# Two-layer backbone with attention, gated convolution and 32 routed experts

A Trainium2 kernel in Tile, and a series of changes to it. Each change is traced through the code, then its result is given.

The kernel carries 512 tokens of width 1024 through an attention layer and a gated-convolution layer, each followed by a 32-expert feed-forward stage, and then a final norm. Weights stream through `raw` tiles in the five-slot pool `rawp`; ScalarE and VectorE split many of them into high and low parts in `whp` and `wlp`, and TensorE accumulates the products in the PSUM tiles `pa` and `pb`. Most modulation columns in `ada` come from generators that Python steps between other work, so the order in which the code writes tiles is fixed when the kernel is traced. In `experts`, tokens are gathered by one-hot matrices, passed through `up`, `mid` and `down`, and most results are added into the DRAM tensor `acc` by `scatter`. Semaphores and slots are derived from the traced reads and writes, so what remains to check includes that each read has a writer and each slot can come free.

## The inputs

The reference program's inputs, by name, type and shape:

~~~text
x: float32 [1, 512, 1024]
c: float32 [1, 1024]
ctx: float32 [1, 256, 1024]
c_ctx: float32 [1024]
w_ada: float32 [2, 1024, 6144]
b_ada: float32 [2, 6144]
g_norm1: float32 [2, 1024]
g_norm2: float32 [2, 1024]
g_final: float32 [1024]
w_in_even: float32 [1, 1024, 1792]
attn_sink: float32 [1, 8]
g_sgu: float32 [1, 512]
w_spatial: float32 [1, 8, 128, 128]
b_spatial: float32 [1, 8, 128]
w_out_even: float32 [1, 1024, 1024]
w_in_odd: float32 [1, 1024, 3072]
conv_w: float32 [1, 3, 1024]
w_out_odd: float32 [1, 1024, 1024]
w_router_group: float32 [2, 1024, 4]
b_router_group: float32 [2, 4]
w_router_expert: float32 [2, 1024, 32]
b_router_expert: float32 [2, 32]
w_gate: float32 [2, 32, 1024, 512]
w_up: float32 [2, 32, 1024, 512]
w_down: float32 [2, 32, 512, 1024]
~~~

## The kernel

This version passes the check below. Parts that the changes do not touch are left out, as marked.

~~~python
from contextlib import ExitStack
import numpy as np
import concourse.bass as bass
import concourse.tile as tile
from concourse import mybir
from concourse._compat import with_exitstack
F32 = mybir.dt.float32
F32R = mybir.dt.float32r
BF16 = mybir.dt.bfloat16
I32 = mybir.dt.int32
AF = mybir.ActivationFunctionType
OP = mybir.AluOpType
AX = mybir.AxisListType
ET = mybir.EngineType
PSUM = bass.MemoryType.PSUM
DRAM = bass.MemoryType.DRAM
D = 1024
S = 512
NB = 4
NE = 32
EPS = 1e-6
FIX = 1
TOP = 3
GAP = [4] * 9
SLOTS = [0]
for _j in range(TOP):
    _s = 1 + TOP + sum(GAP[:_j])
    SLOTS += list(range(_s, _s + GAP[_j])) + [1 + _j]
SLOTS += list(range(1 + TOP + sum(GAP[:TOP]), 32))
CAP = [2 if r < FIX + TOP else 1 for r in SLOTS]
PILED = [CAP[i] == 1 and i < 30 and i % 3 == 0 and i < 16 for i in range(32)]
SPLIT = [c == 1 and r < 31 for c, r in zip(CAP, SLOTS)]
_C = {}
_off = 0
for _n, _w in (("ident", 128), ("sum2", 64), ("dup", 128), ("io1", 128), ("io32", 32), ("io32h", 32), ("io4h", 4), ("rank", 32), ("kbrow", 32),
               ("cap", 32), ("c64", 8), ("tok", 4), ("blk", 4), ("kbcol", 1), ("iop", 1), ("one", 1), ("tri", 128), ("mprev", 128), ("mnext", 128),
               ("cos", 256), ("sin", 256)):
    _C[_n] = (_off, _w)
    _off += _w
NCST = _off
NKEEP = _C["tri"][0]
def _constants():
    c = np.zeros((128, NCST), np.float32)
    def put(name, v):
        o, w = _C[name]
        c[:, o:o + w] = v
# ... lines 47 to 63 left out
    put("io4h", f[:, :4] - 100)
    put("rank", np.array(SLOTS)[None, :])
    e = np.arange(32)
    kb = 31 - e + np.where(e < FIX, (FIX - e) * 65536, 0)
    put("kbrow", kb[None, :])
    put("kbcol", np.tile(kb, 4)[:, None])
    put("cap", 64.0 * np.array(CAP)[None, :])
    put("c64", 64.0 * f[:, :8])
    put("tok", tok)
# ... lines 73 to 77 left out
def backbone_kernel(ctx: ExitStack, tc: tile.TileContext, a, out):
    nc = tc.nc
    V, A, T, G, SP = nc.vector, nc.scalar, nc.tensor, nc.gpsimd, nc.sync
    cp = ctx.enter_context(tc.tile_pool(name="cp", bufs=1))
    bigp = ctx.enter_context(tc.tile_pool(name="bigp", bufs=5))
    rawp = ctx.enter_context(tc.tile_pool(name="rawp", bufs=5))
    whp = ctx.enter_context(tc.tile_pool(name="whp", bufs=4))
    wlp = ctx.enter_context(tc.tile_pool(name="wlp", bufs=4))
    psum = {}
    def banks(es, na, nb):
        psum["A"] = es.enter_context(tc.tile_pool(name="psA", bufs=na, space=PSUM, reuse_waits="tile"))
        psum["B"] = es.enter_context(tc.tile_pool(name="psB", bufs=nb, space=PSUM, reuse_waits="tile"))
    drp = ctx.enter_context(tc.tile_pool(name="drp", bufs=2, space=DRAM))
    def pool(name, bufs):
        return tc.tile_pool(name=name, bufs=bufs, reuse_waits="tile")
    def big():
        t = bigp.tile([128, 4096], F32, name="big")
        return t
    def bigr():
        t = bigp.tile([128, 4096], F32R, name="big")
        return t
    def bankA():
        t = psum["A"].tile([128, 1024], F32, name="pa")
        return t
    def bankB():
        t = psum["B"].tile([128, 512], F32, name="pb")
        return t
    def bank(tag, bufs):
        t = psum["B"].tile([128, 512], F32, name=tag, bufs=bufs)
        return t
    def raw(src):
        t = rawp.tile([128, 2048], F32, name="raw")
        SP.dma_start(t, src)
        return t
    def loaded(w):
        return w[0] if isinstance(w, tuple) else raw(w)
    def split(src):
        h = whp.tile([128, 1024], F32R, name="wh")
        l = wlp.tile([128, 1024], F32R, name="wl")
        A.activation(h, src, AF.Copy)
        V.tensor_tensor(l, src, h.bitcast(F32), OP.subtract)
        return h, l
    def splits(src):
        t = raw(src)
        return [split(t[:, :1024]), split(t[:, 1024:])]
    cT = cp.tile([128, 8, 2], F32)
    SP.dma_start(cT, a["cT"])
    par = cp.tile([128, 160], F32)
    SP.dma_start(par, a["par"])
    first = [raw(a["wada"][0, 0, 0]), raw(a["wada"][0, 0, 1])]
    cst = cp.tile([128, NKEEP], F32)
    SP.dma_start(cst[:, 0:128], a["cst"][:, 0:128])
    xb = big()
    for b in range(NB):
        SP.dma_start(xb[:, b * 1024:(b + 1) * 1024], a["x"][b * 128:(b + 1) * 128, :])
    def C(n):
        o, w = _C[n]
        return cst[:, o:o + w]
# ... lines 136 to 142 left out
    csil = cp.tile([128, 8, 2], F32)
    A.activation(csil, cT, AF.Silu)
    cs4 = cp.tile([128, 8, 4], F32R)
    A.activation(cs4[:, :, 0:2], csil, AF.Copy)
    V.tensor_tensor(cs4[:, :, 2:4], csil, cs4[:, :, 0:2].bitcast(F32), OP.subtract)
    csel = cp.tile([128, 8, 2, 2], F32)
# ... lines 149 to 151 left out
    ada = cp.tile([128, 2, 6, 8], F32)
    mh = cp.tile([128, 4], F32)
    V.memset(mh, -0.5)
    onesb = cp.tile([128, 128], BF16)
    V.memset(onesb, 1.0)
    trib = cp.tile([128, 128], BF16)
    brow = cp.tile([128, 80], F32)
    wrt = cp.tile([128, 2, 8, 36], F32)
    junk = cp.tile([128, 1024], BF16)
    def colsum(l, s, acc, bk):
        pc = bk()
        for k in range(8):
            T.matmul(pc[:, k:k + 1], lhsT=acc[:, k * 128:(k + 1) * 128], rhs=one, start=True, stop=True)
        V.tensor_tensor(ada[:, l, s, :], pc[:, :8], bcol[:, l, s, :], OP.add)
    def ada_gen(pool, todo, bk):
        for l, s in todo:
            acc = pool.tile([128, 1024], F32, tag="acc", name="acc")
            for t in range(4):
                w = raw(a["wada"][l, s, t])
                for j in range(2):
                    k = 2 * t + j
                    src = w[:, j * 1024:(j + 1) * 1024]
                    if k == 0:
                        V.tensor_scalar(acc, src, csil[:, 0, 0:1], None, op0=OP.mult)
                    else:
                        V.scalar_tensor_tensor(acc, src, csil[:, k, 0:1], acc, op0=OP.mult, op1=OP.add)
                yield
            colsum(l, s, acc, bk)
    def ada_pe(pool, l, s, bk, tiles):
        pr = bk()
        for t, w in enumerate(tiles):
            for j in range(2):
                k = 2 * t + j
                for half in range(2):
                    T.matmul(pr[0:2, :], lhsT=csel[:, k, half, :],
                             rhs=w[:, j * 1024 + half * 512:j * 1024 + half * 512 + 512],
                             start=(k == 0 and half == 0), stop=(k == 7 and half == 1))
        row = pool.tile([2, 512], F32, tag="w2k", name="row2", bufs=1)
        A.activation(row, pr[0:2, :], AF.Copy)
        pt = bk()
        for c in range(4):
            T.transpose(pt[:, 2 * c:2 * c + 2], row[:, c * 128:(c + 1) * 128], ident[0:2, 0:2])
        for half in range(2):
            V.tensor_tensor(ada[:, l, s, 4 * half:4 * half + 4], pt[:, :8].rearrange("p (c h) -> p h c", h=2)[:, half, :],
                            bcol[:, l, s, 4 * half:4 * half + 4], OP.add)
    def take(gen, n):
        for _ in range(n):
            next(gen, None)
    def rstd(pool, ss, n, width):
        ms = pool.tile([128, n], F32, name="ms")
        V.tensor_scalar(ms, ss, 1.0 / width, EPS, op0=OP.mult, op1=OP.add)
        r = pool.tile([128, n], F32, name="rs")
        G.tensor_tensor(r, ms, mh[:, :n], op=OP.pow)
        return r
    def sumsq(dst, src):
        A.activation(junk[:, :src.shape[-1]], src, AF.Square, accum_out=dst)
    def bcast(pool, col, name):
        t = pool.tile([128, 1024], F32, name=name)
        spread(t, col)
        return t
    def spread(t, col):
        p = bankA()
        for k in range(8):
            T.matmul(p[:, k * 128:(k + 1) * 128], lhsT=col[:, k:k + 1].to_broadcast([128, 128]), rhs=ident,
                     start=True, stop=True)
        A.activation(t, p, AF.Copy)
    def flip_tokens(xn, nblk, xT):
        n = nblk * 128
        for k in range(0, 8, 2):
# ... lines 221 to 226 left out
            if k % 4:
                A.activation(xT[:, k:k + 2, :], pv, AF.Copy)
            else:
                V.tensor_copy(xT[:, k:k + 2, :], pv)
    def modulate(pool, xT, n, gcol, scol, hH, hL):
        for k in range(8):
            A.activation(hH[:, k, :], xT[:, k, :], AF.Identity, scale=gcol[:, k:k + 1], bias=scol[:, k:k + 1])
            V.tensor_scalar(xT[:, k, :], xT[:, k, :], gcol[:, k:k + 1], scol[:, k:k + 1], op0=OP.mult, op1=OP.add)
            V.tensor_tensor(hL[:, k, :], xT[:, k, :], hH[:, k, :].bitcast(F32), OP.subtract)
    def mm3(po, sH, sL, mH, mL, first, last):
        T.matmul(po, lhsT=sH, rhs=mH, start=first, stop=False)
        T.matmul(po, lhsT=sH, rhs=mL, start=False, stop=False)
        T.matmul(po, lhsT=sL, rhs=mH, start=False, stop=last)
    def out_proj(src, mH, mL, add, tail):
        for half in range(2):
            sub = splits(src[2 * half]) + splits(src[2 * half + 1])
            for b in range(NB):
                po = bankB()
                for k in range(8):
                    wH, wL = sub[k // 2]
                    c = slice((k % 2) * 512, (k % 2) * 512 + 512)
                    tk = slice(b * 128, (b + 1) * 128)
                    mm3(po, mH[k][:, tk], mL[k][:, tk], wH[:, c], wL[:, c], k == 0, k == 7)
                add(half, b, po)
                tail(half, b)
    def v8(t):
        return t.rearrange("p (k n) -> p k n", k=8)
    def v4(t):
        return t.rearrange("p (b d) -> p b d", b=4)
    on_dve = [(0, 2), (0, 3), (0, 4), (1, 0), (0, 5)]
    late = (1, 1)
    l1 = [(1, 2), (1, 3), (1, 4), (1, 5)]
    with ExitStack() as es0:
        mp = es0.enter_context(pool("m0", 2))
        mc = es0.enter_context(pool("m0c", 1))
        banks(es0, 2, 1)
        def bankF():
            return bank("pf", 2)
        def bankP():
            return bank("pp", 1)
        def bankO():
            return bank("po", 1)
        mod = mc.tile([128, 2, 8, 2], F32)
        def ada_rows(s, tiles):
            pr = bankA()
            tiles = tiles + [raw(a["wada"][0, s, t]) for t in range(len(tiles), 4)]
            for t in range(4):
                w = tiles[t]
                for j in range(2):
                    k = 2 * t + j
                    wH, wL = split(w[:, j * 1024:(j + 1) * 1024])
                    for half in range(2):
                        c = slice(half * 512, (half + 1) * 512)
                        T.matmul(pr[0:4, c], lhsT=cs4[:, k, :], rhs=wH[:, c], start=(k == 0), stop=False)
                        T.matmul(pr[0:4, c], lhsT=cs4[:, k, :], rhs=wL[:, c], start=False, stop=(k == 7))
                yield
            row = mp.tile([4, 1024], F32, tag="acc", name="row")
# ... lines 284 to 291 left out
        ss = mc.tile([128, 8], F32, name="ss")
        x4 = v4(xb)
        xTt = big()
        xT = v8(xTt)
        sh = ada_rows(0, first)
        take(sh, 2)
        for b in range(NB):
            sumsq(ss[:, b:b + 1], x4[:, b, :])
        r0 = rstd(mc, ss[:, 0:4], 4, D)
        for b in range(NB):
            V.tensor_scalar(x4[:, b, :], x4[:, b, :], r0[:, b:b + 1], None, op0=OP.mult)
        take(sh, 3)
        scg = ada_rows(1, [])
        take(scg, 1)
        for k in range(8):
            p = bankF()
# ... lines 308 to 321 left out
        for _ in range(2):
            t = rawp.tile([128, 2048], F32R, name="raw")
            held.append(t)
        gsg = mc.tile([128, 512], F32, name="gsg")
        rot = mc.tile([128, 512], F32, name="rot")
        SP.dma_start(rot, a["cst"][:, _C["cos"][0]:])
        msk = mp.tile([128, 384], F32, tag="P", name="msk", bufs=5)
# ... lines 329 to 333 left out
        gc = mc.tile([128, 2, 8], F32)
        sc = mc.tile([128, 2, 8], F32)
# ... lines 336 to 348 left out
        def rope(dst, src, nh, b):
            n = nh * 64
            sv = src.rearrange("p (h g q e) -> p h g q e", h=nh, g=2, q=2)
            t = mp.tile([128, 512], F32, tag="P", name="rt", bufs=5)
# ... lines 353 to 360 left out
        def tok(b):
            return slice(b * 128, (b + 1) * 128)
        gen0 = ada_gen(mp, on_dve, bankF)
        vS = mc.tile([128, 6, 128], F32)
        kT = [t[:, 0:1536].rearrange("p (h n) -> p h n", h=2) for t in held]
        def kv_mm(po, k, b, sH, sL):
            wH, wL = subkv[k // 4]
            c = slice((k % 4) * 256, (k % 4 + 1) * 256)
            mm3(po[:, b * 256:(b + 1) * 256], sH[:, k, tok(b)], sL[:, k, tok(b)], wH[:, c], wL[:, c],
                k == 0 and b % 2 == 0, k == 7 and b % 2 == 1)
        def kv_post(po, n, s):
            pk = po[:, n * 256:n * 256 + 128]
            A.activation(vS[:, s, :], po[:, n * 256 + 128:n * 256 + 256], AF.Copy)
            kr = mp.tile([128, 128], F32, name="kr")
# ... lines 375 to 379 left out
            ks = mp.tile([128, 2, 2, 2, 64], F32R, tag="P", name="ks", bufs=5)
# ... lines 381 to 383 left out
        def kflip(ks, s):
            pt = bankF()
            for g in range(2):
                for h in range(2):
                    T.transpose(pt[:, tok(2 * g + h)], ks[:, g, h].rearrange("p d f -> p (d f)").bitcast(F32), ident)
            for g in range(2):
                A.activation(kT[g][:, :, tok(s)], pt[:, g * 256:g * 256 + 256].rearrange("p (h n) -> p h n", h=2), AF.Copy)
# ... lines 391 to 398 left out
        wsp = mc.tile([128, 8, 128], F32)
        SP.dma_start(wsp, a["wsp"])
        spb = mc.tile([128, 8], F32)
# ... lines 402 to 404 left out
        idb = mc.tile([128, 128], BF16)
        V.tensor_copy(idb, ident)
        mpb = mc.tile([128, 128], BF16)
        V.tensor_copy(mpb, msk[:, 128:256])
        mnb = mc.tile([128, 128], BF16)
# ... lines 410 to 418 left out
        def q_post(po, b):
            qr = mp.tile([128, 512], F32, tag="P", name="qr", bufs=5)
            rope(qr, po, 8, b)
            qs = mp.tile([128, 8, 2, 64], F32R, tag="acc", name="qs")
            qv = qr.rearrange("p (h f) -> p h f", h=8)
            A.activation(qs[:, :, 0, :], qv, AF.Copy)
            V.tensor_tensor(qs[:, :, 1, :], qv, qs[:, :, 0, :].bitcast(F32), OP.subtract)
            return qs
        def qflip(qs, b):
            for g in range(2):
                pt = bankF()
                for h in range(4):
                    T.transpose(pt[:, tok(h)], qs[:, 4 * g + h].rearrange("p d f -> p (d f)").bitcast(F32), ident)
                A.activation(qT[:, 4 * g:4 * g + 4, tok(b)], pt.rearrange("p (h n) -> p h n", h=4), AF.Copy, scale=0.125)
        def q_mm(po, b):
            for k in range(8):
                wH, wL = sub2[k // 2]
                c = slice((k % 2) * 512, (k % 2) * 512 + 512)
                mm3(po, hH[:, k, tok(b)], hL[:, k, tok(b)], wH[:, c], wL[:, c], k == 0, k == 7)
# ... lines 438 to 478 left out
        zs = mc.tile([128, 8], F32)
# ... lines 480 to 527 left out
        def geom(n):
            b, g = divmod(n, 2)
            k0 = max(0, b - 1)
            k1 = min(NB, b + 2)
            return b, g, k0, k1, 2 + k1 - k0
        def score(n, i):
            b, g, k0, k1, nj = geom(n)
            if i == 0:
                st = mp.tile([128, 4, 4], F32, name="st")
# ... lines 537 to 559 left out
            P = mp.tile([128, 640], F32, name="P", bufs=5)
            A.activation(P[:, :nk], pa[:, :nk], AF.Exp, bias=st[:, i, 1:2], accum_out=st[:, i, 2:3])
            Ps.append(P)
        def norm(n):
            b, g, k0, k1, nj = geom(n)
            st, Ps = units[n]
            es = mp.tile([128, 4], F32, name="es")
# ... lines 567 to 575 left out
        def flip(n, j):
            st, Ps = units[n]
            pt = bankF()
            for i in range(4):
                T.transpose(pt[:, tok(i)], Ps[i][:, tok(j)], ident)
            pT = mp.tile([128, 2, 2, 128], F32, name="pT", bufs=3)
            A.activation(pT, pt.rearrange("p (k i q) -> p i k q", k=2, i=2), AF.Copy)
            units[n, j] = pT
# ... lines 584 to 593 left out
        def mixed(n):
            b, g, k0, k1, nj = geom(n)
            po = units.pop((n, "po"))
            d = mA[:, :, 2 * g:2 * g + 2, tok(b)]
            pv = po[:, 0:256].rearrange("p (k q) -> p k q", k=2)
            A.activation(d[:, 0], pv, AF.Copy)
            V.tensor_tensor(d[:, 1], pv, d[:, 0].bitcast(F32), OP.subtract)
        for n in range(2 * NB + 1):
            m = n - 1
            nj = geom(m)[4] if n else 0
            for i in range(4):
# ... lines 605 to 610 left out
                if n and i:
                    mix(m, i - 1)
                take(fill, 1)
                if i % 2 or i == 0 and n % 2:
                    take(gen0, 1)
            if n:
                if nj == 5:
                    flip(m, 4)
                mix(m, 3)
            if n < 2 * NB:
                norm(n)
            take(fill, 1)
            if n:
                if nj == 5:
                    mix(m, 4)
                mixed(m)
        take(fill, 100)
        take(gen0, 100)
        m = mS[0]
        mixH = [mA[:, 0, k, :] for k in range(4)] + [m[:, 0, k, :] for k in range(4)]
        mixL = [mA[:, 1, k, :] for k in range(4)] + [m[:, 1, k, :] for k in range(4)]
    def channel(l, wsrc, mH, mL, lat, following):
        acc = drp.tile([S, D], F32, name="acc")
        with ExitStack() as es:
            ec = es.enter_context(pool("ec%d" % l, 1))
            rt = {}
            with ExitStack() as e2:
                banks(e2, 2, 4)
                early, hv, lv = finish_mixer(l, wsrc, mH, mL, lat, rt, ec, acc)
            banks(es, 3, 2)
            ep = es.enter_context(pool("e%d" % l, 2))
            return experts(l, ep, ec, hv, lv, early, rt, acc, following)
    def finish_mixer(l, wsrc, mH, mL, lat, rt, ec, acc):
        with pool("f%d" % l, 2) as fp, pool("fc%d" % l, 1) as fc:
            gcol = ec.tile([128, 8], F32, name="gcol")
            V.scalar_tensor_tensor(gcol, ada[:, l, 4, :], 1.0, g2n[:, l, :], op0=OP.add, op1=OP.mult)
            rt["gcol"], rt["scol"] = gcol, ada[:, l, 3, :]
            wrg = fc.tile([128, 8, 36], F32)
            V.tensor_tensor(wrg, wrt[:, l], gcol[:, :, None].to_broadcast([128, 8, 36]), OP.mult)
            pb = bankB()
            for k in range(8):
                T.matmul(pb[:, :36], lhsT=ada[:, l, 3, k:k + 1].to_broadcast([128, 128]), rhs=wrt[:, l, k, :],
                         start=(k == 0), stop=(k == 7))
            rb = fc.tile([128, 36], F32)
# ... lines 655 to 657 left out
            h2L = bigr()
            hv, lv = v4(h2H), v4(h2L)
            ss = fc.tile([128, 4, 2], F32, name="ss")
            rr = fc.tile([128, 4], F32, name="rr")
            early = []
            slab = []
            fixed = a["wexp"][l * NE + SLOTS[0]]
            parts = {}
            route = Route(ec, rt)
            def add(half, b, po):
                c = slice(half * 512, half * 512 + 512)
                t = fp.tile([128, 512], F32, name="t")
                V.tensor_tensor(t, po, g1b[:, c], OP.mult)
                V.tensor_tensor(lat[:, b, c], lat[:, b, c], t, OP.add)
                sumsq(ss[:, b, half:half + 1], lat[:, b, c])
                if half:
                    SP.dma_start(acc[b * 128:(b + 1) * 128, :], lat[:, b, :])
            def flip(half, b):
                pt = bankB()
                for k in range(4):
                    T.transpose(pt[:, k * 128:(k + 1) * 128], lat[:, b, half * 512 + k * 128:half * 512 + (k + 1) * 128],
                                ident)
                hT = fp.tile([128, 512], F32, tag="hT%d" % half, name="hT", bufs=4 - 2 * half)
                A.activation(hT, pt, AF.Copy)
                parts[half, b] = hT
            def logits(b):
                pl = bankB()
                for k in range(8):
                    T.matmul(pl[:, :36], lhsT=parts[k // 4, b][:, (k % 4) * 128:(k % 4 + 1) * 128], rhs=wrg[:, k, :],
                             start=(k == 0), stop=(k == 7))
                lg = fp.tile([128, 36], F32, name="lg")
                V.scalar_tensor_tensor(lg, pl[:, :36], rr[:, b:b + 1], rb, op0=OP.mult, op1=OP.add)
                return route.block(b, lg)
            def second(b):
                xn = fp.tile([128, 1024], F32, name="xn", bufs=1)
                V.tensor_scalar(xn, lat[:, b, :], rr[:, b:b + 1], None, op0=OP.mult)
                A.activation(hv[:, b, :], xn, AF.Copy)
                V.tensor_tensor(lv[:, b, :], xn, hv[:, b, :].bitcast(F32), OP.subtract)
            def tail(half, b):
                if half == 0:
                    if b:
                        flip(0, b - 1)
                    return
                if b == 0:
                    flip(0, NB - 1)
                    if l == 0:
                        slab.extend(raw(a["wada"][late[0], late[1], t]) for t in range(4))
                    for t in range(2 - (l == 0)):
                        early.append((raw(fixed[t]),))
                else:
                    flip(1, b - 1)
                s1 = fp.tile([128, 1], F32, name="s1")
                V.tensor_tensor(s1, ss[:, b, 0:1], ss[:, b, 1:2], OP.add)
                V.tensor_scalar(s1, s1, 1.0 / D, EPS, op0=OP.mult, op1=OP.add)
                G.tensor_tensor(rr[:, b:b + 1], s1, mh[:, 0:1], op=OP.pow)
                if b:
                    logits(b - 1)
                if b > 1:
                    second(b - 2)
            out_proj(wsrc, mH, mL, add, tail)
            flip(1, NB - 1)
            routed = logits(NB - 1)
            rt["routed"] = routed
            route.rank()
            rt["g2b"] = bcast(ec, ada[:, l, 5, :], "g2b")
            with tc.issue_after(routed):
                second(NB - 2)
                second(NB - 1)
            for _ in range(2):
                w = big()
                for o in (0, 2048):
                    SP.dma_start(w[:, o:o + 2048], fixed[len(early)])
                    early.append((w[:, o:o + 2048],))
            if slab:
                ada_pe(fc, *late, bankB, slab)
                early.append((raw(fixed[5]),))
        return early, hv, lv
    class Route:
        def __init__(self, ec, rt):
            self.ec, self.rt = ec, rt
            self.A1 = ec.tile([128, 4, 32], F32, name="A1")
            self.A2 = ec.tile([128, 4, 32], F32, name="A2")
            self.Ab = ec.tile([128, 4, 3, 32], BF16, name="Ab")
            self.dm = ec.tile([128, 4], F32, name="dm")
            self.gs = ec.tile([128, 4], F32, name="gs")
            self.xdg = ec.tile([128, 4, 96], F32, name="xdg")
            self.cnt = ec.tile([128, 33], F32, name="cnt")
            rt["XF"] = self.xdg[:, :, 0:32]
            for n, sh, dt in (("X", [128, 4, 32], F32), ("info", [128, 4, 32, 4], F32R), ("infoF", [128, 4, FIX, 4], F32R),
                              ("ordi", [1, 32], I32), ("ovi", [1, 33], I32)):
                t = ec.tile(sh, dt, name=n)
                rt[n] = t
            rt["sort"] = self.sort
        def tl(self, shape, name, dt=F32, bufs=2):
            t = self.ec.tile(shape, dt, tag="z_" + name, name=name, bufs=bufs)
            return t
# ... lines 754 to 764 left out
            def first(x, mx, n, io):
                V.scalar_tensor_tensor(q[:, :n], x, mx, io, op0=OP.is_ge, op1=OP.mult)
                V.tensor_reduce(m, q[:, :n], AX.X, OP.min)
# ... lines 768 to 803 left out
        def sort(self, ep):
            tl, rt, xdg, cnt = self.tl, self.rt, self.xdg, self.cnt
            def bc(x, n):
                return x[:, :, None].to_broadcast([128, 4, n])
# ... lines 808 to 845 left out
            xT = ep.tile([128, 512], F32, tag="sl", name="xTr")
# ... lines 847 to 852 left out
            V.tensor_copy(rt["X"], pqv[:, :, 0:32])
            def infos(dst, n, ix, wt):
                V.tensor_copy(dst[:, :, :, 0], ix)
                A.activation(dst[:, :, :, 1], wt, AF.Copy)
                V.tensor_tensor(dst[:, :, :, 2], wt, dst[:, :, :, 1].bitcast(F32), OP.subtract)
                V.tensor_copy(dst[:, :, :, 3], one[:, :, None].to_broadcast([128, 4, n]))
            infos(rt["info"], 32, pqv[:, :, 32:64], pqv[:, :, 64:96])
            infos(rt["infoF"], FIX, xdg[:, :, 32:32 + FIX], xdg[:, :, 64:64 + FIX])
            ovc = ep.tile([1, 32, 8], F32, tag="sl", name="ovc")
# ... lines 862 to 866 left out
            V.tensor_copy(rt["ovi"], nx)
    def scatter(acc, y, ix):
        G.indirect_dma_start(out=acc, out_offset=bass.IndirectOffsetOnAxis(ap=ix, axis=0), in_=y, in_offset=None,
                             bounds_check=S - 1, oob_is_err=False, compute_op=OP.add)
    def overflow(l, ep, hv, lv, rt, acc):
# ... lines 872 to 874 left out
        with pool("o%d" % l, 1) as op, tc.If(any_over > 0):
            xcol = op.tile([128, 4], F32)
            icol = op.tile([128, 4, 4], F32R)
            O = ep.tile([128, 4, 64], F32R, tag="O", name="Oo", bufs=1)
            inf = op.tile([64, 4], F32)
            ga = op.tile([64, 1], F32)
            ix = op.tile([64, 1], F32)
            ixi = op.tile([64, 1], I32)
            xt = ep.tile([128, 8, 64], F32, tag="xd", name="xo", bufs=2)
            w = rawp.tile([128, 2048], F32, name="raw")
            sl = ep.tile([64, 512], F32, tag="sl", name="slo")
            ht = ep.tile([128, 4, 64], F32, tag="ht", name="hto")
            y = ep.tile([64, 1024], F32, tag="gy", name="yo", bufs=3)
# ... lines 888 to 938 left out
    def experts(l, ep, ec, hv, lv, early, rt, acc, following):
# ... lines 940 to 942 left out
            def onehot(O, c, i, off, w):
                V.tensor_tensor(O[:, :, c:c + w],
                                C("io1")[:, None, off:off + w].to_broadcast([128, 4, w]),
                                (XF if i < FIX else rt["X"])[:, :, i:i + 1].to_broadcast([128, 4, w]), OP.is_equal)
            def slot_info(pi, n, w):
                inf = ep.tile([128, 4, 4], F32, name="inf")
                V.tensor_copy(inf[0:w, :n], pi[0:w, :4 * n].rearrange("p (j c) -> p j c", c=4))
                ga = ep.tile([128, 4], F32, name="ga", bufs=3)
                V.tensor_tensor(ga[0:w, :n], inf[0:w, :n, 1], inf[0:w, :n, 2], OP.add)
                ix = ep.tile([128, 4], F32, name="ix")
                V.scalar_tensor_tensor(ix[0:w, :n], inf[0:w, :n, 3], -8192.0, inf[0:w, :n, 0], op0=OP.mult, op1=OP.add)
                ixi = ep.tile([128, 4], I32, name="ixi", bufs=3)
# ... lines 955 to 957 left out
            def modulated(o, src, k, on_act):
                g, h = gcol[:, k:k + 1], scol[:, k:k + 1]
                if on_act:
                    A.activation(o, src, AF.Identity, scale=g, bias=h)
                else:
                    V.tensor_scalar(o, src, g, h, op0=OP.mult, op1=OP.add)
            def gather_first():
                O = ep.tile([128, 4, 128], F32R, tag="O", name="O1", bufs=1)
                onehot(O, 0, 0, 0, 128)
                rows = ep.tile([128, 1024], F32, tag="gy", name="rows", bufs=3)
# ... lines 968 to 979 left out
                x = ep.tile([128, 8, 128], F32, name="xd", bufs=2)
# ... lines 981 to 989 left out
            def split_modulated(H, L, src, k, n, m=None):
                modulated(H, src, k, True)
                d = ep.tile([128, 256], F32, tag="sl", name="d")
                dv = d[:, :n] if m is None else d[:, :n].rearrange("p (j s) -> p j s", j=m)
                A.activation(dv, H.bitcast(F32), AF.Identity, scale=-1.0, bias=scol[:, k:k + 1])
                V.scalar_tensor_tensor(L, src, gcol[:, k:k + 1], dv, op0=OP.mult, op1=OP.add)
            def gather(grp):
                m = len(grp)
                w = 64 * CAP[grp[0]]
                O = ep.tile([128, 4, 256], F32R, name="O", bufs=1)
# ... lines 1000 to 1004 left out
                else:
                    xs = []
                    for j in range(m):
                        x = ep.tile([128, 8, 128], F32, name="xd", bufs=2)
# ... lines 1009 to 1027 left out
            def inform(grp, O, xs):
# ... lines 1029 to 1037 left out
                if grp[-1] == NE - 1:
                    pd = bankB()
                    T.matmul(pd[:, 0:2], lhsT=C("dup")[0:64], rhs=ix[0:64, m - 2:m], start=True, stop=True)
                    ib = ep.tile([128, 4], F32, name="ib", bufs=1)
# ... lines 1042 to 1048 left out
            ready = {}
            def source(i):
                if i not in known:
                    known[i] = find(i)
                return known[i]
            def find(i):
                if i < FIX:
                    return early
                e = nc.values_load(rt["ordi"][0:1, i:i + 1], engines=[ET.SP], min_val=0, max_val=NE - 1,
                                   skip_runtime_bounds_check_because="an expert's index")
                src = a["wexp"][bass.ds(e + l * NE, 1)]
                tiles = [src[:, t].rearrange("o p f -> (o p) f") for t in range(6)]
                return tiles
            def parted(i, t, w):
                sub = ready.pop((i, t), None)
                if sub is None:
                    sub = part(w)
                return sub
            def part(w):
                w = loaded(w)
                return [split(w[:, :1024]), split(w[:, 1024:])]
            def products(i, two, po, x, k, w, c, first, last):
                if two:
                    xk = x[:, k].rearrange("p h s -> p (h s)")
                    T.matmul(po, lhsT=xk, rhs=w[0][:, c], start=first, stop=False)
                    T.matmul(po, lhsT=xk, rhs=w[1][:, c], start=False, stop=last)
                else:
                    T.matmul(po[0:64 * CAP[i]], lhsT=x[:, k, :], rhs=w[:, c], start=first, stop=last)
            def weights(i, two, t, src):
                if two:
                    return parted(i, t, src)
                w = loaded(src)
                return [w[:, :1024], w[:, 1024:]]
            def up(i, tiles, between=None):
                x = state[i][0]
                pg = bankA()
                for gu in range(2):
                    po = pg[:, gu * 512:gu * 512 + 512]
                    for t in range(2):
                        sub = weights(i, CAP[i] == 1, 2 * gu + t, tiles[2 * gu + t])
                        for kk in range(4):
                            k = 4 * t + kk
                            c = slice((kk % 2) * 512, (kk % 2) * 512 + 512)
                            products(i, CAP[i] == 1, po, x, k, sub[kk // 2], c, k == 0, k == 7)
                        if between:
                            take(between, 2)
                return pg
            def mid(i, pg):
                gs = ep.tile([128, 1024], F32, tag="gy", name="gs", bufs=3)
                if CAP[i] == 1:
                    A.activation(gs, pg, AF.Copy)
                    pt = bankB()
                    for c in range(8):
                        T.matmul(pt[:, c * 64:(c + 1) * 64], lhsT=gs[:, c * 128:(c + 1) * 128], rhs=C("sum2"),
                                 start=True, stop=True)
                    sl = ep.tile([128, 512], F32, name="sl")
                    A.activation(sl[:, :256], pt[:, 0:256], AF.Silu)
                    V.tensor_tensor(sl[:, :256], sl[:, :256], pt[:, 256:512], OP.mult)
                    if not SPLIT[i]:
                        return sl[:, :256].rearrange("p (c s) -> p c s", c=4)
                    ht = ep.tile([128, 4, 2, 64], F32R, name="ht")
                    sv = sl[:, :256].rearrange("p (c s) -> p c s", c=4)
                    A.activation(ht[:, :, 0, :], sv, AF.Copy)
                    V.tensor_tensor(ht[:, :, 1, :], sv, ht[:, :, 0, :].bitcast(F32), OP.subtract)
                    return ht
                A.activation(gs, pg, AF.Copy)
                p2 = []
                for u in range(2):
                    pt = bankB()
                    for c in range(4):
                        T.transpose(pt[:, c * 128:(c + 1) * 128], gs[:, (4 * u + c) * 128:(4 * u + c + 1) * 128], ident)
                    p2.append(pt)
                sl = ep.tile([128, 512], F32, name="sl")
                A.activation(sl, p2[0], AF.Silu)
                V.tensor_tensor(sl, sl, p2[1], OP.mult)
                return sl.rearrange("p (c s) -> p c s", c=4)
            def down(i, tiles, ht, Yt=None, n=0):
                _, gt, ix = state[i]
                w = 64 * CAP[i]
                py = bankA()
                for t in range(2):
                    sub = weights(i, SPLIT[i], 4 + t, tiles[4 + t])
                    for kk in range(2):
                        k = 2 * t + kk
                        for half in range(2):
                            c = slice(half * 512, half * 512 + 512)
                            po = py[0:w, c]
                            if PILED[i]:
                                hk = ht[:, k].rearrange("p h s -> p (h s)")
                                T.matmul(py[:, c], lhsT=hk, rhs=sub[kk][0][:, c], start=(k == 0), stop=False)
                                T.matmul(py[:, c], lhsT=hk, rhs=sub[kk][1][:, c], start=False, stop=(k == 3))
                            elif SPLIT[i]:
                                wH, wL = sub[kk]
                                mm3(po, ht[:, k, 0, :], ht[:, k, 1, :], wH[:, c], wL[:, c], k == 0, k == 3)
                            else:
                                T.matmul(po, lhsT=ht[:, k, :], rhs=sub[kk][:, c], start=(k == 0), stop=(k == 3))
                y = ep.tile([128, 1024], F32, tag="gy", name="y", bufs=3)
                if PILED[i]:
                    A.activation(y[0:64], py[64:128], AF.Copy)
                    V.tensor_tensor(y[0:64], y[0:64], py[0:64], OP.add)
                    V.scalar_tensor_tensor(y[0:64], y[0:64], gt, g2b[0:64], op0=OP.mult, op1=OP.mult)
                    scatter(acc, y[0:64], ix)
                    return
                if Yt is None:
                    V.scalar_tensor_tensor(y[0:w], py[0:w], gt, g2b[0:w], op0=OP.mult, op1=OP.mult)
                    scatter(acc, y[0:w], ix)
                    return
                q = slice(64 * n, 64 * n + 64)
                for half in range(2):
                    c = slice(half * 512, half * 512 + 512)
                    V.scalar_tensor_tensor(y[q, c], py[0:64, c], gt, g2b[0:64, c], op0=OP.mult, op1=OP.mult)
                    A.activation(Yt[q, c], y[q, c], AF.Copy)
                    V.tensor_tensor(Yt[q, 1024 + c.start:1024 + c.stop], y[q, c], Yt[q, c].bitcast(F32), OP.subtract)
            ones = [i for i in range(NE) if CAP[i] == 1]
            twos = [i for i in range(NE) if CAP[i] == 2]
            fours = [ones[j:j + 4] for j in range(0, len(ones), 4)]
            pairs = [twos[j:j + 2] for j in range(FIX, len(twos), 2)]
            tasks = [(g[0], fours[j - 1][0] if j else 0, g) for j, g in enumerate(fours[1:], 1)]
            tasks += [(g[0], pairs[j - 1][-1] + 1 if j else FIX, g) for j, g in enumerate(pairs)]
            tasks.sort()
            running = []
            def steps(i, n):
                while tasks and (n > 0 or tasks[0][0] <= i + 1):
                    if not running:
                        if tasks[0][1] > i:
                            return
                        running.append(gather(tasks[0][2]))
                    if next(running[0], None) is None and tasks[0][2][0] in state:
                        running.pop()
                        tasks.pop(0)
                    n -= 1
            def after_first(O):
                inform([0], O, [state[0][0]])
                yield from gather(fours[0])
            rt["sorting"] = rt["sort"](ep)
            take(rt["sorting"], 1)
            O = gather_first()
            take(rt["sorting"], 9)
            prev = None
            for i in range(NE):
                if i == 1:
                    overflow(l, ep, hv, lv, rt, acc)
                tiles = source(i)
                if i == 0:
                    nxt = source(FIX)
                    for t in range(2):
                        nxt[t] = (raw(nxt[t]),)
                    w = big()
                    for t, o in ((2, 0), (3, 2048)):
                        SP.dma_start(w[:, o:o + 2048], nxt[t])
                        nxt[t] = (w[:, o:o + 2048],)
                    ahead = after_first(O)
                    pg = up(0, tiles, ahead)
                    prev = (0, tiles, mid(0, pg))
                    for t in range(2):
                        ready[FIX, t] = part(nxt[t])
                    take(ahead, 9)
                    continue
                if i == NE - 1:
                    Yt = bigr()
                    V.tensor_tensor(Yt[:, 2048:2560].rearrange("p (b s) -> p b s", b=4),
                                    C("io1")[:, None, :].to_broadcast([128, 4, 128]),
                                    state["ib"][:, :, None].to_broadcast([128, 4, 128]), OP.is_equal)
                    ht = mid(i, up(i, tiles))
                    down(*prev, Yt, 0)
                    down(i, tiles, ht, Yt, 1)
                    following()
                    lt = big()
                    for b in range(NB):
                        SP.dma_start(lt[:, b * 1024:(b + 1) * 1024], acc[b * 128:(b + 1) * 128, :])
                    return v4(lt), Yt
                pg = up(i, tiles)
# ... lines 1221 to 1223 left out
    def combine(lat, Yt, then):
        for b in range(NB):
            for c in (slice(0, 512), slice(512, 1024)):
                po = bankB()
                for n in range(2):
                    T.matmul(po, lhsT=Yt[:, 2048 + b * 128:2176 + b * 128],
                             rhs=Yt[:, n * 1024 + c.start:n * 1024 + c.stop], start=(n == 0), stop=(n == 1))
                V.tensor_tensor(lat[:, b, c], lat[:, b, c], po, OP.add)
            then(b)
    latt = big()
    lat = v4(latt)
    for b in range(NB):
        SP.dma_start(lat[:, b, :], a["x"][b * 128:(b + 1) * 128, :])
    units = {}
    def unit(n):
        if n not in units:
            s = splits(a["win1"][n // 2])
            units[n - n % 2], units[n - n % 2 + 1] = s
        return units.pop(n)
    first = []
    lat, Yt = channel(0, a["wout0"], mixH, mixL, lat, lambda: first.extend(unit(n) for n in range(3)))
    with pool("m1", 2) as mp, pool("m1c", 1) as mc, ExitStack() as es1:
        banks(es1, 2, 4)
        gen1 = ada_gen(mp, l1, bankB)
        ss = mc.tile([128, 4], F32, name="ss")
        gcol = mc.tile([128, 8], F32)
        V.scalar_tensor_tensor(gcol, ada[:, 1, 1, :], 1.0, g1n[:, 1, :], op0=OP.add, op1=OP.mult)
        scol = ada[:, 1, 0, :]
        xnt = big()
        xn = v4(xnt)
        hHt = bigr()
        hLt = bigr()
        hH, hL = v8(hHt), v8(hLt)
        def normed(b):
            sumsq(ss[:, b:b + 1], lat[:, b, :])
            r = rstd(mp, ss[:, b:b + 1], 1, D)
            A.activation(xn[:, b, :], lat[:, b, :], AF.Copy, scale=r)
        def feature_major(b):
            n = slice((b - 1) * 128, (b + 1) * 128)
            for k in range(8):
# ... lines 1264 to 1267 left out
                d = mp.tile([128, 256], F32, name="d")
# ... lines 1269 to 1271 left out
        def in_proj(n, po, w):
            wH, wL = w
            for k in range(8):
                c = slice(k * 128, (k + 1) * 128)
                mm3(po[:, n], wH[:, c], wL[:, c], hH[:, k, n], hL[:, k, n], k == 0, k == 7)
# ... lines 1277 to 1286 left out
        for j in range(8):
            for part in range(3):
# ... lines 1289 to 1293 left out
                if part == 0:
                    bg = mp.tile([128, 512], F32, name="bg")
                    A.activation(bg, po, AF.Copy)
                elif part == 1:
                    cg = mp.tile([128, 512], F32, name="cg")
                    A.activation(cg, po, AF.Copy)
                else:
                    y = mp.tile([128, 512], F32, name="yc")
                    V.tensor_tensor(y, cg, po, OP.mult)
            cv = mp.tile([128, 512], F32, name="cv")
# ... lines 1304 to 1313 left out
    with pool("fin", 2) as fp, ExitStack() as es1:
        banks(es1, 2, 4)
        gfb = bcast(fp, gfin, "gfb")
        ss = fp.tile([128, 4], F32, name="ss")
        def emit(b):
            sumsq(ss[:, b:b + 1], lat[:, b, :])
            r = rstd(fp, ss[:, b:b + 1], 1, D)
            o = fp.tile([128, 1024], F32, name="o")
            V.scalar_tensor_tensor(o, lat[:, b, :], r, gfb, op0=OP.mult, op1=OP.mult)
            SP.dma_start(out[b * 128:(b + 1) * 128, :], o)
        combine(lat, Yt, emit)
def _layout(v):
    def f(n):
        return np.asarray(v[n])
# ... lines 1328 to 1332 left out
    def cols(t):
        return t.reshape(-1, 128).T
# ... lines 1335 to 1342 left out
    def kn(w, kper):
        k, n = w.shape
        return w.reshape(-1, kper, 128, n).transpose(0, 2, 1, 3).reshape(-1, 128, kper * n)
# ... lines 1346 to 1356 left out
def kernel(**inputs):
# ... lines 1358 to 1362 left out
    for name, arr in _layout(inputs).items():
        arrays[f"in_{name}_dram"] = arr
        args[name] = nc.dram_tensor(f"in_{name}_dram", arr.shape, mybir.dt.from_np(arr.dtype),
                                    kind="ExternalInput").ap()
    o = nc.dram_tensor("out_0_dram", (S, D), F32, kind="ExternalOutput").ap()
# ... lines 1368 to 1372 left out
~~~

## The check

Each version is built for the chip and then run in the instruction-level simulator with its race detector on. The run must end, and the outputs must be finite and agree with the reference within bounds. A version can fail by a data race (a PSUM bank conflict among them), a semaphore race, a deadlock, NaN or inf, wrong values, a read of memory that it has not written, or a refusal by the build. The simulator fills memory that was never written with NaN and refuses most reads of bytes that still belong to an earlier tile. Tile gives a tile its slot at its first write; tiles of one tag take their slots in the order in which the code first writes them, while other ready work may be reordered; a deadlock over slots is found when the kernel is built.

## Change 1, to the kernel above

~~~diff
--- before.py
+++ after.py
@@ -20,15 +20,12 @@
 NE = 32
 EPS = 1e-6
 FIX = 1
-TOP = 3
-GAP = [4] * 9
+TOP = 5
 SLOTS = [0]
 for _j in range(TOP):
-    _s = 1 + TOP + sum(GAP[:_j])
-    SLOTS += list(range(_s, _s + GAP[_j])) + [1 + _j]
-SLOTS += list(range(1 + TOP + sum(GAP[:TOP]), 32))
+    SLOTS += list(range(6 + 4 * _j, 10 + 4 * _j)) + [1 + _j]
+SLOTS += list(range(6 + 4 * TOP, 32))
 CAP = [2 if r < FIX + TOP else 1 for r in SLOTS]
-PILED = [CAP[i] == 1 and i < 30 and i % 3 == 0 and i < 16 for i in range(32)]
 SPLIT = [c == 1 and r < 31 for c, r in zip(CAP, SLOTS)]
 _C = {}
 _off = 0
@@ -163,9 +160,9 @@
         for k in range(8):
             T.matmul(pc[:, k:k + 1], lhsT=acc[:, k * 128:(k + 1) * 128], rhs=one, start=True, stop=True)
         V.tensor_tensor(ada[:, l, s, :], pc[:, :8], bcol[:, l, s, :], OP.add)
-    def ada_gen(pool, todo, bk):
+    def ada_gen(pool, todo, bk, bufs=2):
         for l, s in todo:
-            acc = pool.tile([128, 1024], F32, tag="acc", name="acc")
+            acc = pool.tile([128, 1024], F32, tag="acc", name="acc", bufs=bufs)
             for t in range(4):
                 w = raw(a["wada"][l, s, t])
                 for j in range(2):
@@ -253,7 +250,8 @@
         return t.rearrange("p (k n) -> p k n", k=8)
     def v4(t):
         return t.rearrange("p (b d) -> p b d", b=4)
-    on_dve = [(0, 2), (0, 3), (0, 4), (1, 0), (0, 5)]
+    on_dve = [(0, 2), (0, 3), (0, 4)]
+    beside = [(1, 0), (0, 5)]
     late = (1, 1)
     l1 = [(1, 2), (1, 3), (1, 4), (1, 5)]
     with ExitStack() as es0:
@@ -661,6 +659,7 @@
             rr = fc.tile([128, 4], F32, name="rr")
             early = []
             slab = []
+            gen = ada_gen(fp, beside if l == 0 else [], bankB, 1)
             fixed = a["wexp"][l * NE + SLOTS[0]]
             parts = {}
             route = Route(ec, rt)
@@ -694,6 +693,7 @@
                 A.activation(hv[:, b, :], xn, AF.Copy)
                 V.tensor_tensor(lv[:, b, :], xn, hv[:, b, :].bitcast(F32), OP.subtract)
             def tail(half, b):
+                take(gen, 1)
                 if half == 0:
                     if b:
                         flip(0, b - 1)
@@ -715,6 +715,7 @@
                 if b > 1:
                     second(b - 2)
             out_proj(wsrc, mH, mL, add, tail)
+            take(gen, 100)
             flip(1, NB - 1)
             routed = logits(NB - 1)
             rt["routed"] = routed
@@ -1133,22 +1134,12 @@
                         for half in range(2):
                             c = slice(half * 512, half * 512 + 512)
                             po = py[0:w, c]
-                            if PILED[i]:
-                                hk = ht[:, k].rearrange("p h s -> p (h s)")
-                                T.matmul(py[:, c], lhsT=hk, rhs=sub[kk][0][:, c], start=(k == 0), stop=False)
-                                T.matmul(py[:, c], lhsT=hk, rhs=sub[kk][1][:, c], start=False, stop=(k == 3))
-                            elif SPLIT[i]:
+                            if SPLIT[i]:
                                 wH, wL = sub[kk]
                                 mm3(po, ht[:, k, 0, :], ht[:, k, 1, :], wH[:, c], wL[:, c], k == 0, k == 3)
                             else:
                                 T.matmul(po, lhsT=ht[:, k, :], rhs=sub[kk][:, c], start=(k == 0), stop=(k == 3))
                 y = ep.tile([128, 1024], F32, tag="gy", name="y", bufs=3)
-                if PILED[i]:
-                    A.activation(y[0:64], py[64:128], AF.Copy)
-                    V.tensor_tensor(y[0:64], y[0:64], py[0:64], OP.add)
-                    V.scalar_tensor_tensor(y[0:64], y[0:64], gt, g2b[0:64], op0=OP.mult, op1=OP.mult)
-                    scatter(acc, y[0:64], ix)
-                    return
                 if Yt is None:
                     V.scalar_tensor_tensor(y[0:w], py[0:w], gt, g2b[0:w], op0=OP.mult, op1=OP.mult)
                     scatter(acc, y[0:w], ix)
@@ -1190,18 +1181,11 @@
                     overflow(l, ep, hv, lv, rt, acc)
                 tiles = source(i)
                 if i == 0:
-                    nxt = source(FIX)
-                    for t in range(2):
-                        nxt[t] = (raw(nxt[t]),)
-                    w = big()
-                    for t, o in ((2, 0), (3, 2048)):
-                        SP.dma_start(w[:, o:o + 2048], nxt[t])
-                        nxt[t] = (w[:, o:o + 2048],)
                     ahead = after_first(O)
                     pg = up(0, tiles, ahead)
                     prev = (0, tiles, mid(0, pg))
                     for t in range(2):
-                        ready[FIX, t] = part(nxt[t])
+                        ready[FIX, t] = part(source(FIX)[t])
                     take(ahead, 9)
                     continue
                 if i == NE - 1:
~~~

The change sets `TOP` to 5, drops `PILED` and the early load of expert `FIX`, and steps an `ada_gen` over `beside` once per `tail`. Two things are to be checked: whether every `raw` tile of `gen` can get a `rawp` slot given what `slab` and `early` hold, and whether `SLOTS`, `fours` and `pairs` place all 32 experts once with matching `CAP`.

`tail` runs eight times, and for `l` = 0 `gen` has two entries of four `raw` tiles. The four calls of half 0 load those of `(1, 0)`. `tail(1, 0)` runs that entry's `colsum` and loads tile 0 of `(0, 5)`; it then loads four `slab` tiles and `2 - (l == 0)` = 1 `early` tile. These five fill `rawp`.

`tail(1, 1)` asks for tile 1 of `(0, 5)`. `slab` is read by `ada_pe`, whose `pr` is a `pb` tile. The code writes `pr` after the `pc` of the `colsum` for `(0, 5)`, and tiles of one tag are first written in that order. `pc` needs the finished `acc`, and `acc` needs tile 1. The `early` tile is read in `up(0, ...)`, whose one-hot covers the routing of all four blocks; `logits(NB - 1)` takes its `pl` behind the same `pc`. No slot of the five comes free: the circle is closed.

`SLOTS` holds 1 + 25 + 6 = 32 ranks, each once. `CAP` is 2 at 0, 5, 10, 15, 20 and 25; `fours` covers the other 26 and `pairs` the five after expert 0. That place holds.

Verdict: it deadlocks.

Result: the version deadlocked.

~~~text
DeadlockException: Deadlock detected!
Tile raw_2474 (needed by I-2475, InstDMACopy from kernel.py::107) is waiting for a slot of tag 'raw' (without tag= or offset=, a tile's tag is its name) of pool 'rawp' (bufs=5); all of that tag's slots are held by raw_2430, raw_2432, raw_2434, raw_2436, raw_2438.
If the tiles on a line above must be live at the same time, raise bufs= for their tag or give some of them another tag.
  line 1352, in kernel: with _tile.TileContext(nc) as tc:
~~~

## Change 2, to the kernel above

~~~diff
--- before.py
+++ after.py
@@ -1190,18 +1190,11 @@
                     overflow(l, ep, hv, lv, rt, acc)
                 tiles = source(i)
                 if i == 0:
-                    nxt = source(FIX)
-                    for t in range(2):
-                        nxt[t] = (raw(nxt[t]),)
-                    w = big()
-                    for t, o in ((2, 0), (3, 2048)):
-                        SP.dma_start(w[:, o:o + 2048], nxt[t])
-                        nxt[t] = (w[:, o:o + 2048],)
                     ahead = after_first(O)
                     pg = up(0, tiles, ahead)
                     prev = (0, tiles, mid(0, pg))
                     for t in range(2):
-                        ready[FIX, t] = part(nxt[t])
+                        ready[FIX, t] = part(source(FIX)[t])
                     take(ahead, 9)
                     continue
                 if i == NE - 1:
~~~

The change removes the loads of expert `FIX`'s first four weight tiles ahead of `up(0, ...)` and splits its first two from `source(FIX)` after `mid`. Two things are to be checked: whether `part` and later `weights` load the right tiles from the entries now left as plain sources in `known[FIX]`, and whether the `raw`, `wh` and `wl` slots these tiles need come free in the new order.

`source(FIX)` calls `find(1)` once and keeps its six slices of `a["wexp"]` in `known[1]`. An entry is no tuple, so in `part` the call to `loaded` goes to `raw`, and the two `split` calls give the pairs kept as `ready[1, 0]` and `ready[1, 1]`. `CAP[1]` is 1, so `up` pops these two through `parted` and loads entries 2 and 3 itself; `SPLIT[1]` is true and `down` loads 4 and 5. Each slice is loaded once under its own index.

In layer 0 `early` has two `raw` tiles: `fixed[0]`, last read in `up(0, ...)` above the new loads, and `fixed[5]`, read in `down` below them. Four of the five slots can turn over, and each new tile is released by its own splits. In layer 1 the two are `fixed[0]` and `fixed[1]`, both read in `up(0, ...)`.

The four splits take all four `wh` and `wl` slots, last used by `out_proj`, whose matmuls stand above. In `up`, the split of tile 2 stands below the matmuls on `ready[1, 0]`. Every slot these tiles wait for is released by code above them.

Verdict: it passes the check.

Result: the version passed the check.

## Change 3, on top of change 2

~~~diff
--- before.py
+++ after.py
@@ -20,15 +20,12 @@
 NE = 32
 EPS = 1e-6
 FIX = 1
-TOP = 3
-GAP = [4] * 9
+TOP = 5
 SLOTS = [0]
 for _j in range(TOP):
-    _s = 1 + TOP + sum(GAP[:_j])
-    SLOTS += list(range(_s, _s + GAP[_j])) + [1 + _j]
-SLOTS += list(range(1 + TOP + sum(GAP[:TOP]), 32))
+    SLOTS += list(range(6 + 4 * _j, 10 + 4 * _j)) + [1 + _j]
+SLOTS += list(range(6 + 4 * TOP, 32))
 CAP = [2 if r < FIX + TOP else 1 for r in SLOTS]
-PILED = [CAP[i] == 1 and i < 30 and i % 3 == 0 and i < 16 for i in range(32)]
 SPLIT = [c == 1 and r < 31 for c, r in zip(CAP, SLOTS)]
 _C = {}
 _off = 0
@@ -163,9 +160,9 @@
         for k in range(8):
             T.matmul(pc[:, k:k + 1], lhsT=acc[:, k * 128:(k + 1) * 128], rhs=one, start=True, stop=True)
         V.tensor_tensor(ada[:, l, s, :], pc[:, :8], bcol[:, l, s, :], OP.add)
-    def ada_gen(pool, todo, bk):
+    def ada_gen(pool, todo, bk, bufs=2):
         for l, s in todo:
-            acc = pool.tile([128, 1024], F32, tag="acc", name="acc")
+            acc = pool.tile([128, 1024], F32, tag="acc", name="acc", bufs=bufs)
             for t in range(4):
                 w = raw(a["wada"][l, s, t])
                 for j in range(2):
@@ -253,7 +250,8 @@
         return t.rearrange("p (k n) -> p k n", k=8)
     def v4(t):
         return t.rearrange("p (b d) -> p b d", b=4)
-    on_dve = [(0, 2), (0, 3), (0, 4), (1, 0), (0, 5)]
+    on_dve = [(0, 2), (0, 3), (0, 4)]
+    beside = [(1, 0), (0, 5)]
     late = (1, 1)
     l1 = [(1, 2), (1, 3), (1, 4), (1, 5)]
     with ExitStack() as es0:
@@ -661,6 +659,7 @@
             rr = fc.tile([128, 4], F32, name="rr")
             early = []
             slab = []
+            gen = ada_gen(fp, beside if l == 0 else [], bankB, 1)
             fixed = a["wexp"][l * NE + SLOTS[0]]
             parts = {}
             route = Route(ec, rt)
@@ -715,6 +714,7 @@
                 if b > 1:
                     second(b - 2)
             out_proj(wsrc, mH, mL, add, tail)
+            take(gen, 100)
             flip(1, NB - 1)
             routed = logits(NB - 1)
             rt["routed"] = routed
@@ -1133,22 +1133,12 @@
                         for half in range(2):
                             c = slice(half * 512, half * 512 + 512)
                             po = py[0:w, c]
-                            if PILED[i]:
-                                hk = ht[:, k].rearrange("p h s -> p (h s)")
-                                T.matmul(py[:, c], lhsT=hk, rhs=sub[kk][0][:, c], start=(k == 0), stop=False)
-                                T.matmul(py[:, c], lhsT=hk, rhs=sub[kk][1][:, c], start=False, stop=(k == 3))
-                            elif SPLIT[i]:
+                            if SPLIT[i]:
                                 wH, wL = sub[kk]
                                 mm3(po, ht[:, k, 0, :], ht[:, k, 1, :], wH[:, c], wL[:, c], k == 0, k == 3)
                             else:
                                 T.matmul(po, lhsT=ht[:, k, :], rhs=sub[kk][:, c], start=(k == 0), stop=(k == 3))
                 y = ep.tile([128, 1024], F32, tag="gy", name="y", bufs=3)
-                if PILED[i]:
-                    A.activation(y[0:64], py[64:128], AF.Copy)
-                    V.tensor_tensor(y[0:64], y[0:64], py[0:64], OP.add)
-                    V.scalar_tensor_tensor(y[0:64], y[0:64], gt, g2b[0:64], op0=OP.mult, op1=OP.mult)
-                    scatter(acc, y[0:64], ix)
-                    return
                 if Yt is None:
                     V.scalar_tensor_tensor(y[0:w], py[0:w], gt, g2b[0:w], op0=OP.mult, op1=OP.mult)
                     scatter(acc, y[0:w], ix)
~~~

The change sets `TOP` to 5, drops `PILED`, and moves the `beside` entries to an `ada_gen` in `finish_mixer`, run whole after `out_proj`. Two things are to be checked: whether `ada[:, 0, 5, :]` is written before `bcast` reads it for `g2b`, and whether the `raw` tiles of `gen` can get `rawp` slots before `ada_pe`, later in the code, reads `slab`.

`take(gen, 100)` after `out_proj` resumes `gen` to its end: two entries of four yields need nine steps. The `colsum` for `(0, 5)` therefore stands above `rt["g2b"] = bcast(ec, ada[:, l, 5, :], "g2b")`, and the matmuls of `spread` depend on its write. As an order of writes and reads, the first place holds.

For `l` = 0, `tail(1, 0)` has already loaded four `slab` tiles and, with `range(2 - (l == 0))`, one `early` tile. `rawp` has `bufs=5`, so they take every slot. The first tile of `(1, 0)` is the next `raw` tile in the code and needs one of them.

`slab` is read by `ada_pe`. Its `pr` is a `pb` tile written after the two `pc` tiles of `gen`, and one tag's tiles are first written in code order. The first `pc` waits for `acc`, and `acc` for the `raw` tile that has no slot. The fifth slot holds `early[0]`, read in `up(0, ...)`; its one-hot covers the routing of all four blocks, and `flip(1, NB - 1)` and `logits(NB - 1)` take `pb` tiles behind both `pc`. Nothing in the circle can move.

Verdict: it deadlocks.

Result: the version deadlocked.

~~~text
DeadlockException: Deadlock detected!
Tile raw_2658 (needed by I-2659, InstDMACopy from kernel.py::107) is waiting for a slot of tag 'raw' (without tag= or offset=, a tile's tag is its name) of pool 'rawp' (bufs=5); all of that tag's slots are held by raw_2398, raw_2400, raw_2402, raw_2404, raw_2406.
If the tiles on a line above must be live at the same time, raise bufs= for their tag or give some of them another tag.
  line 1351, in kernel: with _tile.TileContext(nc) as tc:
~~~

## Change 4, on top of change 2

~~~diff
--- before.py
+++ after.py
@@ -20,15 +20,12 @@
 NE = 32
 EPS = 1e-6
 FIX = 1
-TOP = 3
-GAP = [4] * 9
+TOP = 5
 SLOTS = [0]
 for _j in range(TOP):
-    _s = 1 + TOP + sum(GAP[:_j])
-    SLOTS += list(range(_s, _s + GAP[_j])) + [1 + _j]
-SLOTS += list(range(1 + TOP + sum(GAP[:TOP]), 32))
+    SLOTS += list(range(6 + 4 * _j, 10 + 4 * _j)) + [1 + _j]
+SLOTS += list(range(6 + 4 * TOP, 32))
 CAP = [2 if r < FIX + TOP else 1 for r in SLOTS]
-PILED = [CAP[i] == 1 and i < 30 and i % 3 == 0 and i < 16 for i in range(32)]
 SPLIT = [c == 1 and r < 31 for c, r in zip(CAP, SLOTS)]
 _C = {}
 _off = 0
@@ -163,9 +160,9 @@
         for k in range(8):
             T.matmul(pc[:, k:k + 1], lhsT=acc[:, k * 128:(k + 1) * 128], rhs=one, start=True, stop=True)
         V.tensor_tensor(ada[:, l, s, :], pc[:, :8], bcol[:, l, s, :], OP.add)
-    def ada_gen(pool, todo, bk):
+    def ada_gen(pool, todo, bk, bufs=2):
         for l, s in todo:
-            acc = pool.tile([128, 1024], F32, tag="acc", name="acc")
+            acc = pool.tile([128, 1024], F32, tag="acc", name="acc", bufs=bufs)
             for t in range(4):
                 w = raw(a["wada"][l, s, t])
                 for j in range(2):
@@ -253,7 +250,8 @@
         return t.rearrange("p (k n) -> p k n", k=8)
     def v4(t):
         return t.rearrange("p (b d) -> p b d", b=4)
-    on_dve = [(0, 2), (0, 3), (0, 4), (1, 0), (0, 5)]
+    on_dve = [(0, 2), (0, 3), (0, 4)]
+    beside = [(1, 0), (0, 5)]
     late = (1, 1)
     l1 = [(1, 2), (1, 3), (1, 4), (1, 5)]
     with ExitStack() as es0:
@@ -661,6 +659,7 @@
             rr = fc.tile([128, 4], F32, name="rr")
             early = []
             slab = []
+            gen = ada_gen(fp, beside if l == 0 else [], bankB, 1)
             fixed = a["wexp"][l * NE + SLOTS[0]]
             parts = {}
             route = Route(ec, rt)
@@ -694,6 +693,7 @@
                 A.activation(hv[:, b, :], xn, AF.Copy)
                 V.tensor_tensor(lv[:, b, :], xn, hv[:, b, :].bitcast(F32), OP.subtract)
             def tail(half, b):
+                take(gen, 2 + 100 * (b == 3))
                 if half == 0:
                     if b:
                         flip(0, b - 1)
@@ -715,6 +715,7 @@
                 if b > 1:
                     second(b - 2)
             out_proj(wsrc, mH, mL, add, tail)
+            take(gen, 100)
             flip(1, NB - 1)
             routed = logits(NB - 1)
             rt["routed"] = routed
@@ -1133,22 +1134,12 @@
                         for half in range(2):
                             c = slice(half * 512, half * 512 + 512)
                             po = py[0:w, c]
-                            if PILED[i]:
-                                hk = ht[:, k].rearrange("p h s -> p (h s)")
-                                T.matmul(py[:, c], lhsT=hk, rhs=sub[kk][0][:, c], start=(k == 0), stop=False)
-                                T.matmul(py[:, c], lhsT=hk, rhs=sub[kk][1][:, c], start=False, stop=(k == 3))
-                            elif SPLIT[i]:
+                            if SPLIT[i]:
                                 wH, wL = sub[kk]
                                 mm3(po, ht[:, k, 0, :], ht[:, k, 1, :], wH[:, c], wL[:, c], k == 0, k == 3)
                             else:
                                 T.matmul(po, lhsT=ht[:, k, :], rhs=sub[kk][:, c], start=(k == 0), stop=(k == 3))
                 y = ep.tile([128, 1024], F32, tag="gy", name="y", bufs=3)
-                if PILED[i]:
-                    A.activation(y[0:64], py[64:128], AF.Copy)
-                    V.tensor_tensor(y[0:64], y[0:64], py[0:64], OP.add)
-                    V.scalar_tensor_tensor(y[0:64], y[0:64], gt, g2b[0:64], op0=OP.mult, op1=OP.mult)
-                    scatter(acc, y[0:64], ix)
-                    return
                 if Yt is None:
                     V.scalar_tensor_tensor(y[0:w], py[0:w], gt, g2b[0:w], op0=OP.mult, op1=OP.mult)
                     scatter(acc, y[0:w], ix)
~~~

The change sets `TOP` to 5, drops `PILED`, and moves the `beside` entries to an `ada_gen` that `tail` steps by two, or to its end at `b == 3`. Two things are to be checked: whether all `raw` tiles of `gen` get and release `rawp` slots around those of `slab` and `early`, and whether the shorter last groups of `fours` and `pairs` suit `gather` and `inform`.

`beside` has two entries of four `raw` tiles. In half 0, `tail` for `b` = 0 and 1 loads the four of `(1, 0)`; `b` = 2 runs their `colsum` and loads two of `(0, 5)`; `b` = 3 may take 102 steps, so it loads the last two and runs the second `colsum`. Each tile is released by its two VectorE reads. `gen` is spent before `tail(1, 0)` puts four `slab` tiles and one `early` tile into the five slots. The next `raw` tile is `fixed[5]`, below `ada_pe`; the `pb` tiles ahead of `pr` need no later `raw` tile, so `slab` is read and released. For `l` = 1 the list is empty. `ada[:, 0, 5, :]` is written above `bcast`.

`CAP` is 2 at 0, 5, 10, 15, 20 and 25. The other 26 experts give six groups of four and `[30, 31]`; `pairs` is `[5, 10]`, `[15, 20]`, `[25]`. `gather` takes `m = len(grp)`, and 2 × 64 = 128 columns fit the 256 of `O`. In `inform`, `ix[0:64, m - 2:m]` is columns 0 and 1, experts 30 and 31. The version it starts from already had a pair group of one, `[15]`.

Verdict: it passes the check.

Result: the version passed the check.
